# A change to a kernel

A Trainium2 kernel in raw Bass. Each change is traced through the code before it is run; then its result is given, and at the end why.

## The inputs

From the reference program:

~~~python
D_MODEL = 1024
BATCH = 1
SEQ = 256
DEPTH = 1
LRU_WIDTH = 512
LRU_BLOCKS = 8
LRU_BD = LRU_WIDTH // LRU_BLOCKS
LRU_C = 8.0
CONV_W = 4
DIFF_HEADS = 4
DIFF_HD = 64
DIFF_QBLK = 128
SWA_HEADS = 8
SWA_KV_HEADS = 2
SWA_GROUP = SWA_HEADS // SWA_KV_HEADS
SWA_HD = 64
WINDOW = 128
SWA_BLK = WINDOW
N_BRANCHES = 3
BRANCH_WIDTH = 512
REL_BUCKETS = 32
REL_MAX_DIST = 128
N_ATTN_HEADS = DIFF_HEADS + SWA_HEADS
N_EXPERTS = 32
TOP_K = 4
D_FF = 1024
SWIGLU_LIMIT = 7.0
SWIGLU_ALPHA = 1.702
MOE_BLK = 128
NORM_EPS = 1e-6
NEG_INF = -1e30
IN_SPLITS = (LRU_WIDTH, LRU_WIDTH,
             DIFF_HEADS * 2 * DIFF_HD, DIFF_HEADS * 2 * DIFF_HD, DIFF_HEADS * 2 * DIFF_HD,
             SWA_HEADS * SWA_HD, SWA_KV_HEADS * SWA_HD, SWA_KV_HEADS * SWA_HD,
             N_BRANCHES * D_MODEL)
IN_WIDTH = sum(IN_SPLITS)
MEM_LEN = 256
SSM_WIDTH = 512
SSM_GROUP = 16
SSM_GROUPS = SSM_WIDTH // SSM_GROUP
SSM_STATE = 64
DSA_HEADS = 8
DSA_HEAD_DIM = 64
IDX_HEADS = 4
IDX_DIM = 64
def setup_inputs(seed=0):
    out = dict(first_inputs(seed))
    for name, value in second_inputs(seed + 1).items():
        if name != "x":
            out[name + "_2"] = value
    return out
def setup_inputs(seed=0):
    import zlib
    import numpy as np
    out = dict(_drawn_inputs(seed))
    spreads = {}
    factors = {'norm_mix': 3.009,
     'lru_ba': 8.0,
     'lru_bx': 8.0,
     'diff_qnorm': 3.5,
     'diff_knorm': 8.0,
     'diff_subln': 3.221,
     'swa_qnorm': 6.079,
     'swa_knorm': 4.982,
     'swa_sinks': 5.72,
     'b1': 4.225,
     'b2': 5.015,
     'g_mem_2': 8.0,
     'lam_re_2': 200.0,
     'c_re_2': 175.616,
     'g_q_2': 30.292,
     'g_k_2': 28.281,
     'g_qm_2': 8.0,
     'g_km_2': 8.0,
     'b_expert_2': 34.092,
     'lam_im_2': 64.0,
     'log_dt_2': 64.0,
     'b_re_2': 64.0,
     'b_im_2': 64.0,
     'c_im_2': 64.0,
     'w_glu_2': 4.536,
     'g_ffn_2': 6.79,
     'b_group_2': 8.0}
    for name, (base, spread) in spreads.items():
        noise = np.random.default_rng([zlib.crc32(name.encode()), seed]).standard_normal(out[name].shape)
        drawn = base * np.exp(spread * noise) if base else spread * noise
        out[name] = jnp.asarray(drawn.astype(out[name].dtype))
    for name, factor in factors.items():
        out[name] = (out[name] * factor).astype(out[name].dtype)
    return out
~~~

## The kernel

This version passes the check below. Parts that the changes do not touch are left out, as marked.

~~~python
import math
from contextlib import ExitStack
import numpy as np
import concourse.bass as bass
from concourse import mybir
ALU = mybir.AluOpType
ACT = mybir.ActivationFunctionType
F32 = mybir.dt.float32
I32 = mybir.dt.int32
AX = mybir.AxisListType.X
NSLOT = 7
SLOT = 4096
NEG = -1.0e30
LOW = -3.0e38
NE = 32
# ... lines 16 to 24 left out
class Marks(dict):
    def __init__(self, none):
        self.none, self.dry = none, True
    def __missing__(self, key):
        assert self.dry, key
        return self.none
    def __setitem__(self, key, value):
        assert (key not in self) if self.dry else (self[key] == value), key
        dict.__setitem__(self, key, value)
# ... lines 34 to 42 left out
class Queue:
    def __init__(self, e, sem):
        self.e, self.sem, self.n, self.met = e, sem, 0, {}
    def wait_ge(self, sem, value):
        if self.met.get(id(sem), 0) < value:
            self.e.wait_ge(sem, value)
            self.met[id(sem)] = value
    @property
    def own(self):
        self.wait_ge(self.sem, self.n)
        return self.e
    def __call__(self, ins):
        ins.then_inc(self.sem, 1)
        self.n += 1
        return self.n
    def mark(self):
        return (self.sem, self.n)
def bc(ap, axis, shape):
    return ap.unsqueeze(axis).to_broadcast(shape)
# ... lines 62 to 72 left out
def build(nc, a, out, ctx):
    sem = lambda name: ctx.enter_context(nc.semaphore(name))
    s_pe, s_act, s_dve, s_pool = (sem(n) for n in ("s_pe", "s_act", "s_dve", "s_pool"))
    s_w = [sem(f"s_w{i}") for i in range(NSLOT)]
    s_x, s_c, s_c2, s_cv, s_vr, s_b, s_gb, s_g, s_wa = (
        sem(n) for n in ("s_x", "s_c", "s_c2", "s_cv", "s_vr", "s_b", "s_gb", "s_g", "s_wa"))
    s_rt, s_b1, s_b2, s_pos, s_ssm, s_bc, s_r2, s_out = (
        sem(n) for n in ("s_rt", "s_b1", "s_b2", "s_pos", "s_ssm", "s_bc", "s_r2", "s_out"))
# ... lines 81 to 86 stand in the diff
    psum = ctx.enter_context(nc.psum_tensor("ps", [128, 4096], F32))
    banks = [psum[:, 512 * i:512 * i + 512] for i in range(8)]
# ... lines 89 to 95 stand in the diff
    def RG_(i, off, *shape):
        n = int(np.prod(shape))
        return cut(ring[:, i * SLOT + off:i * SLOT + off + n], shape)
    def ps(*name):
        return banks[bank[name if len(name) > 1 else name[0]]]
# ... lines 101 to 105 left out
    XV, XNV, YV = A(X, 2, 1024), A(XN, 2, 1024), A(Y, 2, 1024)
# ... lines 107 to 109 left out
    ident, j8, ones, iota, upper = (A(CST + 128 * i, 128) for i in range(5))
    VC = A(VCo, 128)
    CMB, RK, CO_, CNI = A(COL, 2, 32), A(COL + 64, 2, 32), A(COL + 128, 2, 32), A(COL + 192, 32)
# ... lines 113 to 120 left out
    A1, A2, cc, sp, spt, halfb = cols(8), cols(8), cols(8), cols(4), cols(4), cols(8)
# ... lines 122 to 128 left out
    FLG = [small[:, 100 + 2 * i:102 + 2 * i] for i in range(2)]
    rows, row_at = {}, [0]
# ... lines 131 to 143 left out
        rows[name] = row_at[0]
# ... lines 145 to 168 left out
    MG, MT = A(Y, 2, 1024), A(XN, 8, 256)
# ... lines 170 to 177 stand in the diff
    TM = [A(9216 + 768 * i, 768) for i in range(2)]
# ... lines 179 to 194 left out
    TAB = ring[:, 4 * SLOT:6 * SLOT].rearrange("p (j f n) -> p j f n", j=16, f=2)
# ... lines 196 to 208 left out
    MSK, RL, VAL, SCO = A(GMo + 960, 2, 256), A(5120, 4, 256), A(GMo + 1472, 256), A(GMo + 1728, 256)
    KD, KID = A(4096, 2, 128), A(4352, 2, 128)
    NJ = A(7168, 2048)
# ... lines 212 to 219 left out
    HALF = lambda h: slice(512 * h, 512 * h + 512)
    TB = lambda tb: slice(128 * tb, 128 * tb + 128)
    def fetcher(q, sems, done, tag=()):
        held, turn, count = [None] * NSLOT, {}, [0] * NSLOT
        def fetch(name, src, *shape, lane):
            k = turn.get(lane, 0)
            turn[lane] = k + 1
# ... lines 227 to 232 stand in the diff
            slot[tag + name], wts[tag + name] = i, count[i]
        return fetch
    def sync(q):
# ... lines 236 to 270 left out
        for u in range(NE):
            w1, w2 = a["w1"][0, u], a["w2"][0, u]
# ... lines 273 to 323 left out
        for tb in range(2):
# ... lines 325 to 327 left out
    class Tensor:
        def __init__(self, t, sems, tag=()):
            self.t, self.sems, self.tag, self.held, self.turn = t, sems, tag, {}, {}
        def claim(self, *name, lane=ALL):
            name = name if len(name) > 1 else name[0]
            k = self.turn.get(lane, 0)
            self.turn[lane] = k + 1
            i = lane[k % len(lane)]
            if i in self.held:
                self.t.wait_ge(*read[self.held[i]])
            self.held[i] = name
            bank[name] = i
            return banks[i]
# ... lines 341 to 346 left out
        def sums(self, o, pairs):
            for i, (l, r) in enumerate(pairs):
                ins = self.t.e.matmul(o, l, r, start=(i == 0), stop=(i == len(pairs) - 1))
            return self.t(ins)
# ... lines 351 to 364 left out
    def tensor_ada(t, w, p, h, lane=ALL):
        W = RG_(w.weights("ada", p, h), 0, 8, 512)
# ... lines 367 to 374 left out
    def tensor_ada_out(t, w, p, h, lane=ALL):
# ... lines 376 to 423 left out
        W = RG_(w.weights(name), 0, 8, 512)
# ... lines 425 to 429 left out
        W = RG_(w.weights(name), 0, 8, n)
        for tb in range(2):
# ... lines 432 to 435 left out
        c, tb, half = i // 4, i // 2 % 2, i % 2
        if half == 0:
            w.claim("gate", blk, c, tb, lane=FILL)
        W = RG_(w.weights("gate", blk, c), 0, 8, 512)
# ... lines 440 to 458 left out
    def tensor_dense1(t, w):
# ... lines 460 to 475 left out
        t.wait_ge(s_wa, got["wa"])
# ... lines 477 to 542 left out
    def tensor_merge(t, w, blk, name, srcs, order):
        for n in order:
            t.wait_ge(s_dve, dve["branch", blk, n])
            for h in range(2):
                W = RG_(w.weights(name, n, h), 0, 4, 512)
# ... lines 548 to 555 left out
    def tensor_out(t, w, blk):
# ... lines 557 to 562 left out
        W = [RG_(w.weights("wo", blk, h), 0, 8, 512) for h in range(2)]
        for tb in range(2):
            for h in range(2):
                b = w.claim("wo", blk, tb, h)
                pe["wo", blk, tb, h] = w.sums(b[:, :], [(MT[:, k, TB(tb)], W[h][:, k, :]) for k in range(8)])
                if tb == 1:
# ... lines 569 to 587 stand in the diff
        for tb in range(2):
            pe["rt", m, tb] = w.sums(b[:, 64 * tb:64 * tb + n], [(HV[:, k, TB(tb)], W[:, k, :]) for k in range(8)])
# ... lines 590 to 597 left out
        t.wait_ge(s_dve, dve["sel", m])
        b = w.claim("rk", m)
        t.wait_ge(s_c2, 16)
# ... lines 601 to 629 stand in the diff
# ... lines 630 to 635 left out
        for tb in range(2):
# ... lines 637 to 641 left out
        for tb in range(2):
            for h in range(2):
                b = w.claim("y0", tb, h)
                pe["y0", tb, h] = w.sums(b[:, :], [(CT[:, TB(tb)], B2[:, HALF(h)])])
        tensor_ada_out(t, w, 5, 1)
# ... lines 647 to 655 stand in the diff
                if half == 0:
                    for s in range(4):
                        e.matmul(b[32 * s:32 * s + 32, :], pick, B1R[:, HALF(s)], start=True, stop=False)
                for c in (2 * half, 2 * half + 1):
                    if arrive:
                        w.weights("w1", u, c)
                    W = RG_(slot["w1", u, c], 0, 2, 2048)
                    for r in range(2):
                        for s in range(4):
# ... lines 665 to 726 stand in the diff
        tensor_features(t, w, "h3")
        t.wait_ge(s_ssm, got["lam"])
# ... lines 729 to 755 left out
        for i in range(2):
# ... lines 757 to 762 left out
            t.wait_ge(s_bc, got["bc"])
# ... lines 764 to 818 left out
        def up(n, h, lane):
            src = (OSS, OD2, OM)[n]
            W = RG_(w.weights("up", n, h), 0, 4, 512)
# ... lines 822 to 844 left out
        t.wait_ge(s_act, act["yg"])
        W = RG_(w.weights("glu"), 0, 4, 512)
# ... lines 847 to 854 left out
    def tensor_moe2(t, w):
        e = t.e
        t.wait_ge(s_dve, dve["xn4"])
# ... lines 858 to 864 stand in the diff
            t.wait_ge(s_act, act["hg", 2, u])
            for nm in ("w_gate_2", "w_up_2"):
                W = [RG_(w.weights(nm, u, i), 0, 8, 512) for i in range(4)]
                b = w.claim(nm, u, lane=HL)
                pe[nm, u] = t(w.quarters(b, [[(HG[:, r, rows[i]], W[i][:, r, :]) for i in range(4)]
                                             for r in range(8)]))
# ... lines 871 to 879 stand in the diff
                ins = e.transpose(b[:, TB(r)], AC2[:, TB(r)], ident)
            pe["at2", u] = t(ins)
            W = [RG_(w.weights("w_down_2", u, i), 0, 4, 1024) for i in range(4)]
            t.wait_ge(s_act, act["at2", u])
            for h in range(2):
                b = w.claim("l2_2", u, h, lane=YL)
                pe["l2_2", u, h] = t(w.quarters(b, [[(AT_[:, r, rows[i]], W[i][:, r, HALF(h)]) for i in range(4)]
# ... lines 887 to 893 stand in the diff
    class Region:
        def __init__(self, q, m, sem_):
            self.q = Queue(q.e, sem_)
            self.q.met = dict(q.met)
            self.m = m
            flag = FLG[m - 1][0:1, 0:1].bitcast(I32)
            q.wait_ge(s_dve, dve["flag", m])
# ... lines 901 to 930 left out
    def down(t, w, m, x, nk, name):
        for h in range(2):
            W = RG_(w.weights(name, x, h), 0, nk, 512)
# ... lines 934 to 937 left out
    def tensor_past1(t):
        pe["end", 1] = t.n
        p_pe, p_act, p_dve, p_w = past_sems[0]
        with Region(t, 1, p_pe) as r:
# ... lines 942 to 946 left out
            for x in range(NE):
                for s in range(4):
                    W = RG_(w.weights("w1", x, s), 0, 8, 512)
# ... lines 950 to 1065 left out
        for tb in range(2):
# ... lines 1067 to 1071 left out
        for tb in range(2):
# ... lines 1073 to 1084 left out
    def turned_v(v, name, dst, n, gain, after=None):
# ... lines 1086 to 1107 left out
        v(v.own.scalar_tensor_tensor(out=A_, in0=mod[:, p, 8:16], scalar=1.0, in1=vcol(nm, 0, 8),
                                     op0=ALU.add, op1=ALU.mult))
# ... lines 1110 to 1114 left out
        v(v.own.scalar_tensor_tensor(out=cc, in0=cc, scalar=1.0, in1=craw, op0=ALU.add, op1=ALU.mult))
# ... lines 1116 to 1196 left out
        v(v.own.scalar_tensor_tensor(out=XR, in0=XR, scalar=1.0, in1=bc(sp, 2, [128, 4, 256]),
                                     op0=ALU.add, op1=ALU.mult))
        dve["rg"] = v.n
        v(v.own.scalar_tensor_tensor(out=XC, in0=IG, scalar=1.0, in1=XC, op0=ALU.add, op1=ALU.mult))
        v.wait_ge(s_act, act["aa"])
        v(v.own.tensor_tensor(IG, AA, AA, ALU.mult))
        dve["mult"] = v(v.own.scalar_tensor_tensor(out=XR, in0=IG, scalar=1.0, in1=XR, op0=ALU.add, op1=ALU.mult))
# ... lines 1204 to 1286 left out
        for tb in range(2):
# ... lines 1288 to 1293 left out
    def vector_merge(v, blk, name, order, between):
        first = order[0]
# ... lines 1296 to 1310 left out
    def vector_ranks(v, m, cap):
# ... lines 1312 to 1320 left out
        v(v.own.scalar_tensor_tensor(out=RK, in0=rk, scalar=1.0, in1=SEL, op0=ALU.add, op1=ALU.mult))
# ... lines 1322 to 1325 left out
        v(v.own.tensor_reduce(F[:, 0:1], b[:, 64:96], AX, ALU.max))
# ... lines 1327 to 1364 stand in the diff
        v(v.own.reciprocal(rx, ssx))
        dve["xn2"] = scaled_rows(v, XNV, XV, rx)
# ... lines 1367 to 1370 left out
        v.wait_ge(s_b, got["b"])
# ... lines 1372 to 1374 left out
        for tb in range(2):
# ... lines 1376 to 1378 left out
        for tb in range(2):
# ... lines 1380 to 1383 left out
        v(v.own.tensor_reduce(SM, CMB, AX, ALU.add))
        v(v.own.reciprocal(SM, SM))
# ... lines 1386 to 1392 stand in the diff
        vector_ada_out(v, 5, 0)
        for tb in range(2):
# ... lines 1395 to 1399 left out
        v.wait_ge(s_act, act["rows", 1])
        for i in (1, 2, 3):
            dve_n = v(v.own.memset(banks[i][:, :], 0.0))
# ... lines 1403 to 1427 stand in the diff
        v(v.own.tensor_scalar(k, k, MAGIC, None, ALU.subtract))
# ... lines 1429 to 1431 left out
    def vector_dense2(v):
        for tb in range(2):
# ... lines 1434 to 1454 left out
        v.wait_ge(s_pos, got["pos"])
        v(v.own.tensor_copy(PR, PRI.bitcast(I32)))
        own = KD
        v(v.own.tensor_tensor(own, PR.rearrange("p (b q) -> p b q", b=2), bc(ident, 1, [128, 2, 128]), ALU.mult))
        v(v.own.tensor_reduce(POS, own, AX, ALU.add))
        for tb in range(2):
# ... lines 1461 to 1586 left out
        def scans(c):
# ... lines 1588 to 1608 left out
            C, S = TAB[:, js, 0, :], TAB[:, js, 1, :]
# ... lines 1610 to 1647 left out
        for tb in range(2):
# ... lines 1649 to 1653 left out
    def vector_moe2(v):
# ... lines 1655 to 1662 left out
        v.wait_ge(s_r2, got["rt", 2])
# ... lines 1664 to 1667 left out
        for tb in range(2):
# ... lines 1669 to 1671 left out
        for tb in range(2):
# ... lines 1673 to 1679 left out
        for tb in range(2):
# ... lines 1681 to 1685 left out
        for tb in range(2):
# ... lines 1687 to 1692 left out
# ... lines 1693 to 1699 stand in the diff
            v.wait_ge(s_act, act["sg2", u])
# ... lines 1701 to 1707 stand in the diff
            dve["ac2", u] = v(v.own.tensor_tensor(
                AC2.rearrange("p (r q) -> p q r", r=4), ps("w_up_2", u).rearrange("p (q r) -> p q r", r=4),
# ... lines 1710 to 1717 stand in the diff
        scalar_moe1(s)
# ... lines 1719 to 1726 left out
        for tb in range(2):
            n = s(s.own.activation(junk[:, tb, :], src[:, tb, :], ACT.Square, accum_out=ss[:, tb:tb + 1]))
        act["sq", name] = n
    def scalar_start(s):
# ... lines 1731 to 1738 left out
        s.wait_ge(s_w[slot["mem",]], wts["mem",])
# ... lines 1740 to 1742 left out
        for name, src, n in vecs:
            width = 64 if name in ("dqn", "dkn", "sqn", "skn") else 128
            for o in range(0, 128, width):
                e.dma_start(VR[rows[name]:rows[name] + n, o:o + width], src).then_inc(s_vr, 16)
# ... lines 1747 to 1760 left out
        for W, nm in ((WA, "lru_wa"), (WX, "lru_wx")):
            for hf in range(2):
                r = slice(64 * hf, 64 * hf + 64)
                e.dma_start(W[r, :, r], a[nm][0].rearrange("(c h) i j -> h i c j", h=2)[hf]).then_inc(s_wa, 16)
# ... lines 1765 to 1776 left out
        s(s.own.activation(spt, spt, ACT.Exp, scale=-1.0))
# ... lines 1778 to 1789 left out
        for tb in range(2):
# ... lines 1791 to 1795 left out
        c, tb = g // 2, g % 2
# ... lines 1797 to 1846 left out
        for tb in range(2):
# ... lines 1848 to 1872 left out
        for tb in range(2):
# ... lines 1874 to 1884 left out
    def scalar_again(s, m):
        for k in range(0, 8, 2):
            b = ps("rows", m, k)
            s.wait_ge(s_pe, pe["rows", m, k])
# ... lines 1889 to 1891 left out
            else:
                o = XNV.rearrange("p b (r q) -> p b q r", r=8)[:, :, 16 * k:16 * k + 32, :]
# ... lines 1894 to 1915 stand in the diff
        s.wait_ge(s_dve, dve["nm", 1])
# ... lines 1917 to 1962 stand in the diff
            s.wait_ge(s_dve, dve["x2", tb])
            n = s(s.own.activation(XNV[:, tb, :], XV[:, tb, :], ACT.Square, accum_out=ssx[:, tb:tb + 1]))
# ... lines 1965 to 1978 left out
        for tb in range(2):
# ... lines 1980 to 2042 left out
        for tb in range(2):
# ... lines 2044 to 2047 left out
    def scalar_moe2(s):
        scalar_again(s, 2)
        s.wait_ge(s_dve, dve["nm", 2])
        for tb in range(2):
# ... lines 2052 to 2054 left out
        s.wait_ge(s_dve, dve["nm", 3])
# ... lines 2056 to 2070 stand in the diff
            act["at2", u] = s(s.own.activation(ATB[u % 2][:, 0:4, :],
# ... lines 2072 to 2083 stand in the diff
        pool["bd"] = g(g.own.memset(RG_(3, 2048, 2048), 0.0))
# ... lines 2085 to 2115 left out
    block = ctx.enter_context(nc.Block())
# ... lines 2117 to 2172 left out
~~~

## The check

Each version is built for the chip and then run in the instruction-level simulator with its race detector on. The run must end, and the outputs must be finite and agree with the reference within bounds. A version can fail by a data race, a semaphore race, a deadlock, NaN or inf, wrong values, a read of memory that it has not written, or a refusal by the build. The simulator fills memory that was never written with NaN and refuses most reads of bytes that still belong to an earlier tile.

## Change 1, to the kernel above

~~~diff
--- before.py
+++ after.py
@@ -81,6 +81,7 @@
     past_sems = [[sem(f"p{n}{i}") for n in ("pe", "act", "dve")] + [[sem(f"pw{i}_{j}") for j in range(NSLOT)]]
                  for i in range(2)]
     s_pb, s_bb = sem("s_pb"), sem("s_bb")
+    s_px, s_py, s_ps = sem("s_px"), sem("s_py"), sem("s_ps")
     ring = ctx.enter_context(nc.sbuf_tensor("ring", [128, NSLOT * SLOT], F32))
     ar = ctx.enter_context(nc.sbuf_tensor("ar", [128, 24400], F32))
     small = ctx.enter_context(nc.sbuf_tensor("small", [128, 128], F32))
@@ -89,7 +90,8 @@
     gd = nc.dram_tensor("bias_rows", (12, 384), F32).ap()
     pe, act, dve, pool, got, wts, slot, bank = (Marks(0) for _ in range(8))
     read = Marks((s_pe, 0))
-    tables = (pe, act, dve, pool, got, wts, slot, bank, read)
+    px, py, psp = Marks(0), Marks(0), Marks(0)
+    tables = (pe, act, dve, pool, got, wts, slot, bank, read, px, py, psp)
     def A(off, *shape, part=None):
         n = int(np.prod(shape))
         return cut(ar[:, off:off + n] if part is None else ar[part[0]:part[1], off:off + n], shape)
@@ -170,8 +172,12 @@
     MEMT = A(Y, 8, 256)
     OTMP = [A(HT + 512 * i, 512) for i in range(2)]
     HGB = [A(1024 * i, 8, 128) for i in range(2)]
+    AT1, AC1, YG1 = A(2048, 8, 128), A(3072, 4, 256), A(4096, 4, 256)
+    SB1, SWB1 = A(5120, 2, 128), A(5376, 2, 512)
+    SWT1 = [A(6400 + 1024 * i, 4, 256) for i in range(2)]
+    TM1 = [A(8448 + 768 * i, 768) for i in range(2)]
     ATB = [A(2048 + 1024 * i, 8, 128) for i in range(2)]
-    ACB, YG_ = A(4096, 4, 256), [A(5120 + 1024 * i, 1024) for i in range(2)]
+    YG_ = [A(5120 + 1024 * i, 1024) for i in range(2)]
     SB = [A(7168 + 256 * i, 2, 128) for i in range(2)]
     SWB = A(7680, 2, 2, 128)
     SWT = [A(8192 + 512 * i, 2, 256) for i in range(2)]
@@ -227,6 +233,9 @@
             i = lane[k % len(lane)]
             if held[i] is not None:
                 q.wait_ge(done, pe[("free",) + held[i]])
+                if held[i][0] in ("w1", "w2"):
+                    q.wait_ge(s_px, px[("free",) + held[i]])
+                    q.wait_ge(s_py, py[("free",) + held[i]])
             q.e.dma_start(RG_(i, 0, *shape), src).then_inc(sems[i], 16)
             count[i] += 16
             held[i] = tag + name
@@ -569,19 +578,25 @@
                     w.free("wo", blk, h)
                 if blk == 1 and tb == 0 and h == 0:
                     tensor_ada_out(t, w, 4, 1)
-    TL1, TL2, HL, YL = (4, 5, 6), (3, 4, 5), (0, 1, 2), (6, 7)
-    TL1X = (7, 0)
+    TL2, HL, YL = (3, 4, 5), (0, 1, 2), (6, 7)
+    SP1 = (4, 5, 6, 7)
     flag = lambda u: CNI.bitcast(I32)[0:1, u:u + 1]
-    def either(q, u, limit, body, count=None):
-        n, met = q.n, dict(q.met)
-        if count is None:
-            count = q.e.value_load(flag(u))
-        with q.e.If(count > limit):
+    def only(t, count, limit, body):
+        n, met = t.n, dict(t.met)
+        with t.e.If(count > limit):
             body()
-        q.met = met
-        with q.e.Else():
-            q.e.wait_ge(q.sem, n)
-            q.e.nop().then_inc(q.sem, q.n - n)
+        assert t.n == n
+        t.met = met
+    def either(t, x, count, limit, body):
+        n, m, met = t.n, x.n, dict(t.met)
+        with t.e.If(count > limit):
+            body()
+        assert t.n == n
+        t.met = met
+        with t.e.Else():
+            if m > 0:
+                t.e.wait_ge(x.sem, m)
+            t.e.nop().then_inc(x.sem, x.n - m)
     def tensor_route(t, w, m, W, n, cap):
         b = w.claim("rt", m)
         t.wait_ge((s_rt, s_r2)[m - 1], got["rt", m])
@@ -601,29 +616,24 @@
         w.sums(b[:, 0:32], [(upper, SEL[:, 0, :])])
         w.sums(b[:, 32:64], [(upper, SEL[:, 1, :]), (ones, SEL[:, 0, :])])
         pe["rk", m] = w.sums(b[:, 64:96], [(ones, SEL[:, 0, :]), (ones, SEL[:, 1, :])])
-    def gather(t, w, m, u, lane):
-        b = w.claim("swt", m, u, lane=lane)
-        t.wait_ge(s_dve, dve["sel", m, u])
-        for i in range(2 if m == 1 else 1):
-            for tb in range(2):
-                ins = t.e.transpose(b[:, TB(2 * i + tb)], SWB[:, i, tb, :], ident)
-        pe["swt", m, u] = t(ins)
-        t.wait_ge(s_act, act["rows", m])
+    def gather(t, w, u, lane):
+        b = w.claim("swt", 2, u, lane=lane)
+        t.wait_ge(s_dve, dve["sel", 2, u])
+        for tb in range(2):
+            ins = t.e.transpose(b[:, TB(tb)], SWB[:, 0, tb, :], ident)
+        pe["swt", 2, u] = t(ins)
+        t.wait_ge(s_act, act["rows", 2])
         for h in range(2):
-            b = w.claim("hg", m, u, h, lane=lane)
+            b = w.claim("hg", 2, u, h, lane=lane)
             for k in range(4):
-                pe["hg", m, u, h, k] = w.sums(b[:, TB(k)], [(XNV[:, tb, TB(4 * h + k)], SB[u % 2][:, tb, :])
+                pe["hg", 2, u, h, k] = w.sums(b[:, TB(k)], [(XNV[:, tb, TB(4 * h + k)], SB[u % 2][:, tb, :])
                                                            for tb in range(2)])
-    def spread(t, w, m, u, lane):
-        def block(i):
-            t.wait_ge(s_act, act["yg", m, u, i])
-            for tb in range(2):
-                for h in range(2):
-                    b = w.claim("sp", m, u, i, tb, h, lane=TL1X if i else lane)
-                    pe["sp", m, u, i, tb, h] = w.sums(b[:, :], [(SWT[u % 2][:, i, TB(tb)], YG_[i][:, HALF(h)])])
-        block(0)
-        if m == 1:
-            either(t, u, 64, lambda: block(1))
+    def spread(t, w, u, lane):
+        t.wait_ge(s_act, act["yg2", u])
+        for tb in range(2):
+            for h in range(2):
+                b = w.claim("sp", 2, u, tb, h, lane=lane)
+                pe["sp", 2, u, tb, h] = w.sums(b[:, :], [(SWT[u % 2][:, 0, TB(tb)], YG_[0][:, HALF(h)])])
     def tensor_moe1(t, w):
         e = t.e
         tensor_ada(t, w, 5, 0)
@@ -647,9 +657,58 @@
         t.wait_ge(s_dve, dve["banks"])
         t.wait_ge(s_dve, dve["flag", 1])
         t.wait_ge(s_b1, 16)
-        gather(t, w, 1, 0, TL1)
+        x, y, z = Queue(e, s_px), Queue(e, s_py), Queue(e, s_ps)
+        def weights_turned(u, n0, lane):
+            b = w.claim("sw1", u, n0, lane=lane)
+            t.wait_ge(s_dve, dve["sel", 1, u])
+            for n in range(2):
+                for tb in range(2):
+                    ins = e.transpose(b[:, TB(2 * n + tb)], SWB1[:, tb, TB(n0 + n)], ident)
+            return ins
+        def rows_in(u, h, lane):
+            t.wait_ge(s_act, act["rows", 1])
+            b = w.claim("hg", 1, u, h, lane=lane)
+            for k in range(4):
+                m = w.sums(b[:, TB(k)], [(XNV[:, tb, TB(4 * h + k)], SB1[:, tb, :]) for tb in range(2)])
+                pe["hg", 1, u, h, k] = m
+        def gather1(u, count, between):
+            pe["sw1", u, 0] = t(weights_turned(u, 0, (4,)))
+            rows_in(u, 0, (5,))
+            between()
+            only(t, count, 64, lambda: weights_turned(u, 2, (6,)))
+            rows_in(u, 1, (4,))
+            pe["sw1", u, 2] = pe["hg", 1, u, 1, 0]
+        def spread1(u, count):
+            b = [w.claim("sp", u, c, lane=(SP1[c],)) for c in range(4)]
+            def rows(n, tb, first, last):
+                for c in range(4):
+                    r = slice(32 * c, 32 * c + 32)
+                    ins = e.matmul(b[c][:, 256 * tb:256 * tb + 256], SWT1[u % 2][r, n, TB(tb)], YG1[r, n, :],
+                                   start=first, stop=last)
+                return ins
+            t.wait_ge(s_act, act["yg", u, 0])
+            n, met = z.n, dict(t.met)
+            with e.If(count > 32):
+                for tb in range(2):
+                    t.wait_ge(s_act, act["yg", u, 1])
+                    rows(1, tb, True, False)
+                    def later():
+                        t.wait_ge(s_act, act["yg", u, 3])
+                        rows(2, tb, False, False)
+                        rows(3, tb, False, False)
+                    only(t, count, 64, later)
+                    ins = rows(0, tb, False, True)
+                z(ins)
+            t.met = met
+            with e.Else():
+                for tb in range(2):
+                    ins = rows(0, tb, True, True)
+                ins.then_inc(s_ps, z.n - n)
+            psp["sp", u] = z.n
+        counts = [e.value_load(flag(0))]
+        gather1(0, counts[0], lambda: None)
         for u in range(NE):
-            HG, AT_ = HGB[u % 2], ATB[u % 2]
+            HG, count = HGB[u % 2], counts[u]
             pick = ident[0:32, u:u + 1].to_broadcast([32, 32])
             t.wait_ge(s_act, act["hg", 1, u])
             def layer1(b, n, half, arrive):
@@ -665,62 +724,82 @@
                             ins = e.matmul(b[32 * s:32 * s + 32, :], HG[:, 2 * c + r, 32 * n:32 * n + 32],
                                            W[:, r, HALF(s)], start=False, stop=(c == 3 and r == 1))
                 return ins
-            def layer2(b, n, arrive):
+            def layer2(b, n, arrive, first):
                 for s in range(4):
                     if arrive and s % 2 == 0:
                         w.weights("w2", u, s // 2)
                     W = RG_(slot["w2", u, s // 2], 0, 2, 2, 1024)
-                    for h in range(2):
-                        for r in range(2):
-                            ins = e.matmul(b[64 * h + 32 * r:64 * h + 32 * r + 32, :],
-                                           AT_[:, 2 * s + r, 32 * n:32 * n + 32], W[:, s % 2, r, HALF(h)],
-                                           start=(s == 0), stop=(s == 3))
+                    for r in range(2):
+                        for c in range(4):
+                            ins = e.matmul(b[32 * c:32 * c + 32, 0:256], AT1[:, 2 * s + r, 32 * n:32 * n + 32],
+                                           W[:, s % 2, r, 256 * c:256 * c + 256], start=(s == 0 and r == 0),
+                                           stop=(s == 3 and r == 1))
+                            if first is not None:
+                                first(ins)
+                                first = None
                 return ins
-            def turn_act(k, passes):
-                b = w.claim("at", u, k, lane=TL1)
+            def turn_act(k, passes, lane):
+                b = w.claim("at", u, k, lane=lane)
                 t.wait_ge(s_dve, dve["ac", u, passes[-1]])
                 for i, n in enumerate(passes):
                     for r in range(2):
-                        ins = e.transpose(b[:, TB(2 * i + r)], ACB[:, n, TB(r)], ident)
-                pe["at", u, k] = t(ins)
-            bl = [w.claim("l1", u, n, lane=(n,)) for n in range(4)]
-            count = e.value_load(flag(u))
+                        ins = e.transpose(b[:, TB(2 * i + r)], AC1[:, n, TB(r)], ident)
+                return ins
+            def turn_first():
+                pe["at", u, 0] = t(turn_act(0, (0,), (7,)))
+            b0 = w.claim("l1", u, 0, lane=(0,))
             for half in range(2):
-                done = t(layer1(bl[0], 0, half, True))
-                def further():
-                    with e.If(count > 64):
-                        with e.If(count > 96):
-                            layer1(bl[3], 3, half, False)
-                        layer1(bl[2], 2, half, False)
-                    t(layer1(bl[1], 1, half, False))
-                either(t, u, 32, further, count)
+                m = t(layer1(b0, 0, half, True))
+                pe["l1", u, half] = m
+                if half == 1 and u + 1 < NE:
+                    counts.append(e.value_load(flag(u + 1)))
+                def passes():
+                    def fourth():
+                        w.claim("l1", u, 3, lane=(3,)) if half == 0 else None
+                        layer1(ps("l1", u, 3), 3, half, False)
+                    def later():
+                        only(t, count, 96, fourth)
+                        w.claim("l1", u, 2, lane=(2,)) if half == 0 else None
+                        layer1(ps("l1", u, 2), 2, half, False)
+                    only(t, count, 64, later)
+                    w.claim("l1", u, 1, lane=(1,)) if half == 0 else None
+                    x(layer1(ps("l1", u, 1), 1, half, False))
+                either(t, x, count, 32, passes)
                 for c in (2 * half, 2 * half + 1):
                     w.free("w1", u, c)
-            pe["l1", u, 0], pe["l1x", u] = done, t.n
-            if u > 0:
-                spread(t, w, 1, u - 1, TL1)
-            turn_act(0, (0,))
+                    px["free", "w1", u, c], py["free", "w1", u, c] = x.n, 0
+                if half == 0 and u > 0:
+                    spread1(u - 1, counts[u - 1])
+            px["l1", u] = x.n
             if u + 1 < NE:
-                gather(t, w, 1, u + 1, TL1)
+                gather1(u + 1, counts[u + 1], turn_first)
+            else:
+                turn_first()
+            only(t, count, 32, lambda: turn_act(1, (1,), (5,)))
             t.wait_ge(s_act, act["at", u, 0])
-            pe["l2", u, 0] = t(layer2(w.claim("l2", u, 0, lane=(7,)), 0, True))
+            def first_second(ins):
+                pe["at", u, 1] = t(ins)
+            pe["l2", u, 0] = t(layer2(w.claim("l2", u, 0, lane=(7,)), 0, True, first_second))
             def second():
-                turn_act(1, (1,))
+                def first_third(ins):
+                    px["at", u, 2] = x(ins)
+                only(t, count, 64, lambda: turn_act(2, (2, 3), (6,)))
                 t.wait_ge(s_act, act["at", u, 1])
-                pe["l2", u, 1] = t(layer2(w.claim("l2", u, 1, lane=(1,)), 1, False))
+                x(layer2(w.claim("l2", u, 1, lane=(1,)), 1, False, first_third))
             def later():
-                turn_act(2, (2, 3))
-                b = [w.claim("l2", u, n, lane=(n,)) for n in (2, 3)]
                 t.wait_ge(s_act, act["at", u, 2])
-                with e.If(count > 96):
-                    layer2(b[1], 3, False)
-                pe["l2x", u] = t(layer2(b[0], 2, False))
-            count = e.value_load(flag(u))
-            either(t, u, 32, second, count)
-            either(t, u, 64, later, count)
+                def fourth():
+                    layer2(w.claim("l2", u, 3, lane=(3,)), 3, False, None)
+                only(t, count, 96, fourth)
+                y(layer2(w.claim("l2", u, 2, lane=(2,)), 2, False, None))
+            either(t, x, count, 32, second)
+            px["l2", u] = x.n
+            either(t, y, count, 64, later)
+            py["l2", u] = y.n
             for g in range(2):
                 w.free("w2", u, g)
-        spread(t, w, 1, NE - 1, TL1)
+                px["free", "w2", u, g], py["free", "w2", u, g] = x.n, y.n
+        spread1(NE - 1, counts[NE - 1])
     def tensor_dense2(t, w):
         e = t.e
         t.wait_ge(s_dve, dve["xn3"])
@@ -858,7 +937,7 @@
         tensor_features(t, w, "h4")
         t.wait_ge(s_dve, dve["h4"])
         tensor_route(t, w, 2, W36, 36, 32)
-        gather(t, w, 2, 0, TL2)
+        gather(t, w, 0, TL2)
         for u in range(NE // 4):
             HG, AT_ = HGB[u % 2], ATB[u % 2]
             rows = [slice(32 * i, 32 * i + 32) for i in range(4)]
@@ -871,9 +950,9 @@
                 for i in range(4):
                     w.free(nm, u, i)
             if u > 0:
-                spread(t, w, 2, u - 1, TL2)
+                spread(t, w, u - 1, TL2)
             if u + 1 < NE // 4:
-                gather(t, w, 2, u + 1, TL2)
+                gather(t, w, u + 1, TL2)
             t.wait_ge(s_dve, dve["ac2", u])
             b = w.claim("at2", u, lane=TL2)
             for r in range(4):
@@ -887,7 +966,7 @@
                                                     for r in range(4)]))
             for i in range(4):
                 w.free("w_down_2", u, i)
-        spread(t, w, 2, NE // 4 - 1, TL2)
+        spread(t, w, NE // 4 - 1, TL2)
     def settle(q, m):
         for s, table in ((s_pe, pe), (s_act, act), (s_dve, dve)):
             q.wait_ge(s, table["end", m])
@@ -1327,38 +1406,41 @@
         read["rk", m] = v.mark()
         v(v.own.tensor_scalar(F[:, 1:2], F[:, 0:1], float(cap), None, ALU.is_gt))
         dve["flag", m] = v(v.own.tensor_copy(F[:, 0:1].bitcast(I32), F[:, 1:2]))
-    def vector_select(v, m, u):
+    def vector_select1(v, u):
+        if u > 0:
+            v.wait_ge(s_pe, pe["hg", 1, u - 1, 1, 3])
+        v(v.own.tensor_tensor(SB1, bc(iota, 1, [128, 2, 128]), RK[:, :, u:u + 1].to_broadcast([128, 2, 128]),
+                              ALU.is_equal))
+        for tb in range(2):
+            four = bc(SB1[:, tb].rearrange("p (n s) -> p n s", n=4), 2, [128, 4, 4, 32])
+            k = v(v.own.tensor_scalar(SWB1[:, tb].rearrange("p (n c s) -> p n c s", n=4, c=4), four,
+                                      CMB[:, tb, u:u + 1], None, ALU.mult))
+        dve["sel", 1, u] = k
+    def vector_select(v, u):
         if u > 1:
-            v.wait_ge(s_pe, pe["hg", m, u - 2, 1, 3])
+            v.wait_ge(s_pe, pe["hg", 2, u - 2, 1, 3])
         if u > 0:
-            v.wait_ge(s_pe, pe["swt", m, u - 1])
-        if m == 1:
-            v(v.own.tensor_tensor(SB[u % 2], bc(iota, 1, [128, 2, 128]), RK[:, :, u:u + 1].to_broadcast([128, 2, 128]),
-                                  ALU.is_equal))
-            for i in range(2):
-                for tb in range(2):
-                    twice = bc(SB[u % 2][:, tb, 64 * i:64 * i + 64].rearrange("p (n s) -> p n s", n=2), 2,
-                               [128, 2, 2, 32])
-                    k = v(v.own.tensor_scalar(SWB[:, i, tb, :].rearrange("p (n d s) -> p n d s", n=2, d=2), twice,
-                                              CMB[:, tb, u:u + 1], None, ALU.mult))
-        else:
-            four = [z[:, :, 4 * u:4 * u + 4].unsqueeze(3).to_broadcast([128, 2, 4, 32]) for z in (RK, CMB)]
-            S = SB[u % 2].rearrange("p b (x s) -> p b x s", x=4)
-            v(v.own.tensor_tensor(S, iota[:, 0:32].unsqueeze(1).unsqueeze(1).to_broadcast([128, 2, 4, 32]), four[0],
-                                  ALU.is_equal))
-            k = v(v.own.tensor_tensor(SWB[:, 0].rearrange("p b (x s) -> p b x s", x=4), S, four[1], ALU.mult))
-        dve["sel", m, u] = k
-    def vector_spread(v, m, u):
-        def block(i):
-            for tb in range(2):
-                for h in range(2):
-                    v.wait_ge(s_pe, pe["sp", m, u, i, tb, h])
-                    o = YV[:, tb, HALF(h)]
-                    v(v.own.tensor_tensor(o, ps("sp", m, u, i, tb, h)[:, :], o, ALU.add))
-                    read["sp", m, u, i, tb, h] = v.mark()
-        block(0)
-        if m == 1:
-            either(v, u, 64, lambda: block(1))
+            v.wait_ge(s_pe, pe["swt", 2, u - 1])
+        four = [z[:, :, 4 * u:4 * u + 4].unsqueeze(3).to_broadcast([128, 2, 4, 32]) for z in (RK, CMB)]
+        S = SB[u % 2].rearrange("p b (x s) -> p b x s", x=4)
+        v(v.own.tensor_tensor(S, iota[:, 0:32].unsqueeze(1).unsqueeze(1).to_broadcast([128, 2, 4, 32]), four[0],
+                              ALU.is_equal))
+        k = v(v.own.tensor_tensor(SWB[:, 0].rearrange("p b (x s) -> p b x s", x=4), S, four[1], ALU.mult))
+        dve["sel", 2, u] = k
+    def vector_spread1(v, u):
+        v.wait_ge(s_ps, psp["sp", u])
+        for c in range(4):
+            o = YV[:, :, 256 * c:256 * c + 256]
+            v(v.own.tensor_tensor(o, ps("sp", u, c).rearrange("p (b n) -> p b n", b=2), o, ALU.add))
+            read["sp", u, c] = v.mark()
+        dve["y", 1, u] = v.n
+    def vector_spread(v, u):
+        for tb in range(2):
+            for h in range(2):
+                v.wait_ge(s_pe, pe["sp", 2, u, tb, h])
+                o = YV[:, tb, HALF(h)]
+                v(v.own.tensor_tensor(o, ps("sp", 2, u, tb, h)[:, :], o, ALU.add))
+                read["sp", 2, u, tb, h] = v.mark()
     def vector_moe1(v):
         v.wait_ge(s_act, act["sq", "x1"])
         mean_root(v, ssx, 1024.0, "x1")
@@ -1386,7 +1468,7 @@
         dve["cmb", 1] = v(v.own.tensor_tensor(CMB, CMB, bc(SM, 2, [128, 2, 32]), ALU.mult))
         vector_ranks(v, 1, 128)
         v.wait_ge(s_c2, 16)
-        vector_select(v, 1, 0)
+        vector_select1(v, 0)
         v.wait_ge(s_pe, pe["ct"])
         dve["ct"] = v(v.own.tensor_copy(CT, ps("ct")[0:32, 0:256]))
         read["ct"] = v.mark()
@@ -1403,25 +1485,30 @@
         dve["banks"] = dve_n
         for u in range(NE):
             if u + 1 < NE:
-                vector_select(v, 1, u + 1)
+                vector_select1(v, u + 1)
+            if u > 0:
+                vector_spread1(v, u - 1)
             for n in range(4):
-                M = TM[n % 2]
+                M = TM1[n % 2]
                 glu, lin, sg = (M[:, 256 * i:256 * i + 256] for i in range(3))
                 b = ps("l1", u, n)
-                v.wait_ge(s_pe, pe["l1", u, 0] if n == 0 else pe["l1x", u])
+                if n == 0:
+                    v.wait_ge(s_pe, pe["l1", u, 1])
+                else:
+                    v.wait_ge(s_px, px["l1", u])
                 dve["glu", u, n] = v(v.own.tensor_scalar(glu, b[:, 0:512:2], 7.0, None, ALU.min))
                 v(v.own.tensor_scalar(lin, b[:, 1:512:2], 7.0, -7.0, ALU.min, ALU.max))
                 read["l1", u, n] = v.mark()
                 v(v.own.scalar_tensor_tensor(out=lin, in0=lin, scalar=1.0, in1=glu, op0=ALU.add, op1=ALU.mult))
                 v.wait_ge(s_act, act["sg", u, n])
-                if u > 0:
-                    v.wait_ge(s_pe, pe["at", u - 1, (0, 1, 2, 2)[n]])
-                o = ACB[:, n, :].rearrange("p (r q) -> p q r", r=2)
+                if u > 0 and n < 2:
+                    v.wait_ge(s_pe, pe["at", u - 1, n])
+                elif u > 0:
+                    v.wait_ge(s_px, px["at", u - 1, 2])
+                o = AC1[:, n, :].rearrange("p (r q) -> p q r", r=2)
                 dve["ac", u, n] = v(v.own.tensor_tensor(o, lin.rearrange("p (q r) -> p q r", r=2),
                                                         sg.rearrange("p (q r) -> p q r", r=2), ALU.mult))
-                if n == 0 and u > 0:
-                    vector_spread(v, 1, u - 1)
-        vector_spread(v, 1, NE - 1)
+        vector_spread1(v, NE - 1)
     def vector_angles(v, ang, k):
         v(v.own.tensor_scalar(k, ang, 1.0 / TWO_PI, None, ALU.mult))
         v(v.own.tensor_scalar(k, k, MAGIC, None, ALU.add))
@@ -1693,7 +1780,7 @@
         v(v.own.tensor_tensor(GS2, GS2, GG, ALU.mult))
         dve["cmb", 2] = v(v.own.tensor_tensor(CMB, EX, bc(GS2, 2, [128, 2, 32]), ALU.mult))
         vector_ranks(v, 2, 32)
-        vector_select(v, 2, 0)
+        vector_select(v, 0)
         v(v.own.memset(YV, 0.0))
         for u in range(NE // 4):
             sg = TM[0][:, 0:512]
@@ -1701,7 +1788,7 @@
             v(v.own.tensor_tensor(sg, ps("w_gate_2", u)[:, :], sg, ALU.mult))
             read["w_gate_2", u] = v.mark()
             if u + 1 < NE // 4:
-                vector_select(v, 2, u + 1)
+                vector_select(v, u + 1)
             v.wait_ge(s_pe, pe["w_up_2", u])
             if u > 0:
                 v.wait_ge(s_pe, pe["at2", u - 1])
@@ -1710,8 +1797,8 @@
                 sg.rearrange("p (q r) -> p q r", r=4), ALU.mult))
             read["w_up_2", u] = v.mark()
             if u > 0:
-                vector_spread(v, 2, u - 1)
-        vector_spread(v, 2, NE // 4 - 1)
+                vector_spread(v, u - 1)
+        vector_spread(v, NE // 4 - 1)
     def scalar(s):
         scalar_start(s)
         scalar_dense1(s)
@@ -1894,22 +1981,21 @@
                 n = s(s.own.activation(o, b.rearrange("p (b q r) -> p b q r", b=2, r=8), ACT.Copy))
             read["rows", m, k] = s.mark()
         act["rows", m] = n
-    def scalar_gather(s, m, u, l1):
-        s.wait_ge(s_pe, pe["swt", m, u])
-        n = 3 - m
+    def scalar_gather(s, u):
+        s.wait_ge(s_pe, pe["swt", 2, u])
         if u > 1:
-            s.wait_ge(s_pe, pe["sp", m, u - 2, n - 1, 1, 1])
-        s(s.own.activation(SWT[u % 2][:, 0:n, :], ps("swt", m, u)[:, 0:256 * n].rearrange("p (i q) -> p i q", i=n),
+            s.wait_ge(s_pe, pe["sp", 2, u - 2, 1, 1])
+        s(s.own.activation(SWT[u % 2][:, 0:1, :], ps("swt", 2, u)[:, 0:256].rearrange("p (i q) -> p i q", i=1),
                            ACT.Copy))
-        read["swt", m, u] = s.mark()
+        read["swt", 2, u] = s.mark()
         for h in range(2):
-            s.wait_ge(s_pe, pe["hg", m, u, h, 3])
+            s.wait_ge(s_pe, pe["hg", 2, u, h, 3])
             if u > 1:
-                s.wait_ge(s_pe, l1(u - 2))
+                s.wait_ge(s_pe, pe["w_up_2", u - 2])
             n = s(s.own.activation(HGB[u % 2][:, 4 * h:4 * h + 4, :],
-                                   ps("hg", m, u, h)[:, :].rearrange("p (k s) -> p k s", k=4), ACT.Copy))
-            read["hg", m, u, h] = s.mark()
-        act["hg", m, u] = n
+                                   ps("hg", 2, u, h)[:, :].rearrange("p (k s) -> p k s", k=4), ACT.Copy))
+            read["hg", 2, u, h] = s.mark()
+        act["hg", 2, u] = n
     def scalar_moe1(s):
         scalar_again(s, 1)
         s.e.dma_start(B1R, a["b1"][0]).then_inc(s_b1, 16)
@@ -1917,46 +2003,76 @@
         for tb in range(2):
             n = s(s.own.activation(CMB[:, tb, :], E[:, tb, 0:32], ACT.Exp, bias=NM[:, tb:tb + 1]))
         act["cmb", 1] = n
-        l1 = lambda u: pe["l1x", u]
-        scalar_gather(s, 1, 0, l1)
         def sigmoid(u, n):
-            M = TM[n % 2]
+            M = TM1[n % 2]
             s.wait_ge(s_dve, dve["glu", u, n])
             act["sg", u, n] = s(s.own.activation(M[:, 512:768], M[:, 0:256], ACT.Sigmoid, scale=1.702))
-        def evict(u, n, done):
-            s.wait_ge(s_pe, done)
+        def weights_turned(u, n0):
+            s.wait_ge(s_pe, pe["sw1", u, n0])
+            if u > 1:
+                s.wait_ge(s_ps, psp["sp", u - 2])
+            s(s.own.activation(SWT1[u % 2][:, n0:n0 + 2, :], ps("sw1", u, n0).rearrange("p (n q) -> p n q", n=2),
+                               ACT.Copy))
+            read["sw1", u, n0] = s.mark()
+        def rows_in(u, h):
+            s.wait_ge(s_pe, pe["hg", 1, u, h, 3])
+            if u > 1:
+                s.wait_ge(s_pe, pe["l1", u - 2, 1])
+                s.wait_ge(s_px, px["l1", u - 2])
+            n = s(s.own.activation(HGB[u % 2][:, 4 * h:4 * h + 4, :],
+                                   ps("hg", 1, u, h).rearrange("p (k s) -> p k s", k=4), ACT.Copy))
+            read["hg", 1, u, h] = s.mark()
+            if h == 1:
+                act["hg", 1, u] = n
+        def turned_act(u, k, passes):
+            if k < 2:
+                s.wait_ge(s_pe, pe["at", u, k])
+            else:
+                s.wait_ge(s_px, px["at", u, k])
+            if u > 0:
+                s.wait_ge(s_pe, pe["l2", u - 1, 0])
+                s.wait_ge(s_px, px["l2", u - 1])
+                s.wait_ge(s_py, py["l2", u - 1])
+            for i, n in enumerate(passes):
+                o = AT1.rearrange("p (s r) n -> p r s n", s=4)[:, :, :, 32 * n:32 * n + 32]
+                m = s(s.own.activation(o, ps("at", u, k)[:, 256 * i:256 * i + 256].rearrange(
+                    "p (r s n) -> p r s n", r=2, s=4), ACT.Copy))
+            read["at", u, k] = s.mark()
+            act["at", u, k] = m
+        def evict(u, n):
+            if n == 0:
+                s.wait_ge(s_pe, pe["l2", u, 0])
+            elif n == 1:
+                s.wait_ge(s_px, px["l2", u])
+            else:
+                s.wait_ge(s_py, py["l2", u])
+            if u > 0:
+                s.wait_ge(s_ps, psp["sp", u - 1])
             s.wait_ge(s_dve, dve["ac", u, n])
-            for h in range(2):
-                k = s(s.own.activation(YG_[n // 2][64 * (n % 2):64 * (n % 2) + 64, HALF(h)],
-                                       ps("l2", u, n)[64 * h:64 * h + 64, :], ACT.Copy))
+            act["yg", u, n] = s(s.own.activation(YG1[:, n, :], ps("l2", u, n)[:, 0:256], ACT.Copy))
             read["l2", u, n] = s.mark()
-            return k
+        weights_turned(0, 0)
+        rows_in(0, 0)
+        weights_turned(0, 2)
+        rows_in(0, 1)
         for u in range(NE):
             sigmoid(u, 0)
-            turned_act(s, u, 0, (0,))
             if u + 1 < NE:
-                scalar_gather(s, 1, u + 1, l1)
+                weights_turned(u + 1, 0)
+            sigmoid(u, 1)
+            if u + 1 < NE:
+                rows_in(u + 1, 0)
+            turned_act(u, 0, (0,))
+            if u + 1 < NE:
+                weights_turned(u + 1, 2)
+                rows_in(u + 1, 1)
+            turned_act(u, 1, (1,))
+            sigmoid(u, 2)
+            sigmoid(u, 3)
+            evict(u, 0)
+            turned_act(u, 2, (2, 3))
             for n in (1, 2, 3):
-                sigmoid(u, n)
-            turned_act(s, u, 1, (1,))
-            if u > 0:
-                s.wait_ge(s_pe, pe["sp", 1, u - 1, 1, 1, 1])
-            evict(u, 0, pe["l2", u, 0])
-            turned_act(s, u, 2, (2, 3))
-            act["yg", 1, u, 0] = evict(u, 1, pe["l2", u, 1])
-            for n in (2, 3):
-                k = evict(u, n, pe["l2x", u])
-            act["yg", 1, u, 1] = k
-    def turned_act(s, u, k, passes):
-        s.wait_ge(s_pe, pe["at", u, k])
-        if u > 1:
-            s.wait_ge(s_pe, pe["l2x", u - 2])
-        for i, n in enumerate(passes):
-            o = ATB[u % 2].rearrange("p (s r) n -> p r s n", s=4)[:, :, :, 32 * n:32 * n + 32]
-            m = s(s.own.activation(o, ps("at", u, k)[:, 256 * i:256 * i + 256].rearrange(
-                "p (r s n) -> p r s n", r=2, s=4), ACT.Copy))
-        read["at", u, k] = s.mark()
-        act["at", u, k] = m
+                evict(u, n)
     def scalar_dense2(s):
         e = s.e
         for tb in range(2):
@@ -2056,15 +2172,14 @@
         for tb in range(2):
             n = s(s.own.activation(EX[:, tb, :], E40[:, tb, 0:32], ACT.Exp, bias=NM[:, tb:tb + 1]))
         act["ex"] = n
-        l1 = lambda u: pe["w_up_2", u]
-        scalar_gather(s, 2, 0, l1)
+        scalar_gather(s, 0)
         for u in range(NE // 4):
             s.wait_ge(s_pe, pe["w_gate_2", u])
             if u > 0:
                 s.wait_ge(s_dve, dve["ac2", u - 1])
             act["sg2", u] = s(s.own.activation(TM[0][:, 0:512], ps("w_gate_2", u)[:, :], ACT.Sigmoid))
             if u + 1 < NE // 4:
-                scalar_gather(s, 2, u + 1, l1)
+                scalar_gather(s, u + 1)
             s.wait_ge(s_pe, pe["at2", u])
             if u > 1:
                 s.wait_ge(s_pe, pe["l2_2", u - 2, 1])
@@ -2072,12 +2187,12 @@
                                                ps("at2", u)[:, :].rearrange("p (f s) -> p f s", f=4), ACT.Copy))
             read["at2", u] = s.mark()
             if u > 0:
-                s.wait_ge(s_pe, pe["sp", 2, u - 1, 0, 1, 1])
+                s.wait_ge(s_pe, pe["sp", 2, u - 1, 1, 1])
             for h in range(2):
                 s.wait_ge(s_pe, pe["l2_2", u, h])
                 n = s(s.own.activation(YG_[0][:, HALF(h)], ps("l2_2", u, h)[:, :], ACT.Copy))
                 read["l2_2", u, h] = s.mark()
-            act["yg", 2, u, 0] = n
+            act["yg2", u] = n
     def gpsimd(g):
         pool["wax"] = g(g.own.memset(A(WAXo, 1024), 0.0))
         g.wait_ge(s_dve, dve["x2", 1])
~~~

### Trace

1. Hunks in order.
- Semaphores s_px, s_py, s_ps are added, with tables px, py, psp.
- New SBUF views, in words: AT1 2048–3071, AC1 3072–4095, YG1 4096–5119, SB1 5120–5375, SWB1 5376–6399, SWT1 6400–8447, TM1 8448–9983. HGB stays at 0–2047, and ACB goes.
- The fetcher also waits on px and py before refilling a slot that held w1 or w2.
- `either` now counts on a separate queue, and `only` is new. `gather` and `spread` serve m=2 alone.
- tensor_moe1 gains gather1, spread1, a layer 2 on 256-column quarters, and banks 4–7 by fixed lanes.
- Vector gains select1, spread1 and new waits; it loses its conditional.
- Scalar loses the m argument and gains weights_turned, rows_in, turned_act and evict as local functions.
- The moe2 hunks are renames.

2. Space and views. The new views run 0–9983 without overlap. The old ones reached 9216+1536=10752, so nothing new leaves the old footprint. SB1 and SWB1 are written by `vector_select1(v, 0)` at 5120–6399, where YG_ used to be written later. Whether an earlier reader of those words is still active depends on lines left out, and no printed line shows one.

3. Layer 2 mathematics. `b[32*c:32*c+32, 0:256]` accumulates over s=0..3 and r=0..1, starting at s=r=0. Each c is its own quadrant, and the Trainium skill's PSUM page puts the zero region at bank × quadrant, so no start clears another c. YG1[32c+i, n, j] therefore holds slot 32n+i, column 256c+j. SWB1 repeats each 32 slots over c, so its transpose gives SWT1[32c+s, n, 128tb+q]. The spread contracts partitions 32c..32c+31 into bank 4+c, columns 256tb+j. Vector adds that to `YV[:, :, 256 * c:256 * c + 256]` through "p (b n)". The shapes are [128,2,256] on both sides, with one PSUM input.

4. Spread groups. Does starting tb=1 damage tb=0? It clears the bank's bits, but the tb=0 group has already ended with `rows(0, tb, False, True)`, and bits are cleared, not data. For count 20 the Else runs rows(0, tb, True, True). For 50 it runs 1, 0; for 100 it runs 1, 2, 3, 0. Four row tiles run, but each has its own bank, so no two row tiles meet in one bank. Start partitions 0/32/64/96 are the permitted tile positions.

5. Counters. For count 20 at u=0: half 0 Else raises s_px to 1, half 1 to 2, and the second-pass Else adds 2 to reach 4. For count 50: two layer-1 increments, then first_third gives 3 and the layer-2 end gives 4. Both give px["l1",0]=2, px["at",0,2]=3, px["l2",0]=4. At u=31 the end is 128. s_py rises by 1 per u either way.
The Else waits for m before its nop, so the nop cannot overtake an earlier matmul's increment. spread1's Else puts its increment on its last matmul; matmuls complete in program order. The bodies of `only` never call t, and met is restored after each branch, so no skipped wait is remembered as met.

6. Conditional claims. With count ≤32, l1(u,1) never claims bank 1, yet Vector reads that bank. Could Scalar be reading l2(u-1,1) there then? Vector reaches n=1 only after `v.wait_ge(s_act, act["sg", u, n])` at n=0, and sigmoid(u,0) follows evict(u-1,3) on Scalar. That orders the two. In the other direction, evict(u,1) waits `dve["ac", u, n]`, which comes after Vector's read.
In bank 6, sw1(u+1,2) may be skipped, so its wait for Vector's sp(u-1,2) is skipped too. But Scalar reads only after hg(u+1,1,0). That follows turn_first, which waits ac(u,0), and vector_spread1(u-1) stands before it. At u=0 the PE has waited for dve["banks"]. For u=31 there is no gather, but turn_first still supplies the wait.

7. Bank 5: hg(u+1,0), then at(u,1) if taken, then sp(u,1). The skipped claim matters little, since both readers are Scalar; sp waits unconditionally for read at(u,1). Bank 7: sp(u-1,3), at(u,0), l2(u,0), sp(u,3), each claimed unconditionally. Bank 4: sw1(u+1,0), hg(u+1,1), sp(u,0), likewise.

8. SBUF reuse. SB1 is single: select1(u+1) waits hg(u,1,3), after both weight transposes and all row matmuls. SWT1 waits psp sp(u-2), and YG1 waits sp(u-1). AT1 waits all of l2(u-1) on three semaphores. AC1 n=0 and n=1 wait pe at(u-1,n), and n=2,3 wait px at(u-1,2). HGB waits l1(u-2,1) and px l1(u-2). The at(u,1) mark sits on layer 2's first matmul, after the transposes it stands for.

9. Deadlock, middle trip u=5.
- PE: l1 half 0, spread1(4), half 1, sw1(6,0), hg(6,0), turn_first, hg(6,1), at 1, l2.
- Scalar: sigmoid 0, sw1(6,0), sigmoid 1, hg(6,0), at 0, sw1(6,2), hg(6,1), at 1, sigmoids 2 and 3, evict 0, at 2, evicts.
- hg(6,1) on bank 4 needs read sw1(6,0), which comes before any wait on at 0. at(5,1) needs ac(5,1), hence sigmoid 1, also early.
- turn_act(2) needs ac(5,3); sigmoid 3 follows at 1, whose mark is already out on layer 2's first matmul. spread1(4) needs yg(4,·) from Scalar's previous trip.
- select1(6) needs hg(5,1,3) from PE's previous trip. No cycle appears.

10. Stale reads. Skipped passes read banks 1–3, zeroed by the memset, and banks 5 and 6, which hold former results. Bank 6's first read at u=0 needs all 512 columns written earlier; 512-column claims such as "y0" exist, though which bank each takes rests on left-out lines. The stale outputs reach only pass slices that spread1 does not use.

11. Weights. w1 frees carry pe and px, with py=0, which emits no wait. w2 frees carry pe, px and py. The key `("free",) + held[i]` matches `px["free", "w1", u, c]`.
At the end, evict(31,1..3) may still write YG1 when Vector leaves the loop at count ≤32. Scalar's next squaring comes after it on the same queue. The dense2 lines that would wait on that are left out, so this stays a small risk.

12. counts keeps 32 loaded values, where the old code reloaded `count` twice per trip. At most three are needed at once. The Trainium skill does not say how registers are released.

13. Weighing: no fault followed from a printed line. The riskiest new access is the unconditional read of bank 6 as sw1(u+1,2) with its claim skipped; turn_first's `t.wait_ge(s_dve, dve["ac", u, passes[-1]])` closes it. What remains open is the left-out overlap at 5120–6399, the handover to dense2 and the live counts. The forecast is a pass.

Verdict before the run: it passes the check (chance of passing: 75 in 100).

### Result

The version passed the check. It also gave the right result on a Trainium2 chip.

## Why change 1 passed

A near version failed with a data race:

~~~text
RaceCondition: Single-core race (core 0)
WRITE(ring) without proper synchronization with prior op READ(ring) which is PE instruction #1103, but this WRITE is only synchronized with PE instructions through #1098. The current op is SDMA packets on HWDGE queue of SP (qSPDynamicHW) engines 0,1,2,3,4,5,6,7,8,9,10,11,12,13,14,15 (#43 on engine 0).
Prior Instruction I-2561 :  PE Matmult out=[dt.float32@ps_set+512:[[4096, 32], [1, 512]]] in=[dt.float32@ring_set+16384:[[28672, 128], [1, 512]], dt.float32@ar_set+32:[[24400, 128], [1, 32]]] start_tensor_calc=False stop_tensor_calc=False tile_size=(128, 32) tile_position=(0, 0) 
[cut]
~~~

From that version to this one (the hunks that bear on the fault; 4 others are left out):

~~~diff
--- before.py
+++ after.py
@@ -234,4 +234,7 @@
             if held[i] is not None:
                 q.wait_ge(done, pe[("free",) + held[i]])
+                if held[i][0] in ("w1", "w2"):
+                    q.wait_ge(s_px, px[("free",) + held[i]])
+                    q.wait_ge(s_py, py[("free",) + held[i]])
             q.e.dma_start(RG_(i, 0, *shape), src).then_inc(sems[i], 16)
             count[i] += 16
~~~

The easiest break was weight-slot reuse. Change 1 moves the second and later passes off `s_pe`: `x(layer1(ps("l1", u, 1), 1, half, False))` counts on `s_px`, so a first-pass count no longer covers them.

The near version lacks the two added fetcher waits. Its message pairs an SP DMA writing `ring` with a PE Matmult reading it. 16384 = 4 × `SLOT`, so that is slot 4. `ps_set+512` is bank 1, and `ar_set+32` is `HGB[0]` with k = 0 and n = 1. That is the second pass of layer 1 at chunk c = 0, for an even `u`; which `u` is not printed. The DMA was ordered through PE #1098, not #1103.

The passing kernel records `px["free", "w1", u, c]` after the conditional and makes the refill wait on `s_px`. For `w2` it waits on `s_px` and `s_py`, covering passes three and four. When a branch is skipped, `Else` supplies the count.

The code and the message decide the case: a refill must be ordered after every reader of the slot, whichever semaphore counts it. The PSUM page supports the step that engine-attached increments fire on completion. The near version on a chip: not run.

The trace in hindsight. Step 11 decided it: it matched `("free",) + held[i]` with the new keys and noted `px` for w1, `px` and `py` for w2. Step 13 nevertheless ranked bank 6 as riskiest; its closing line holds.

Step 12 is false twice. "reloaded `count` twice per trip": for u > 0 the old tensor queue loaded the flag three times, since `spread` called `either` without a count. "At most three are needed at once": two, because `spread1(u - 1, ...)` runs in half 0, before `flag(u + 1)` is loaded in half 1.

The last sentence of step 10 is false too. For a count from 65 to 96 the fourth pass is skipped, yet `spread1` runs `rows(3, tb, False, False)` over its stale slice. That is harmless because `SB1` gives an empty slot weight zero, so finite stale values add nothing. In step 1, `evict` is not gained: the old `scalar_moe1` already had it as a local function.

Steps 2, 10, 11 and 12 left doubts resting on unseen lines or unstated register release; the pass and the correct chip result show none of them broke this run.

To carry over. When conditional readers of a shared buffer move to their own semaphores, check that every refill of that buffer is ordered after the readers that each of those semaphores counts, and that the skipped branch still supplies the count.
